# A change to a kernel

A Trainium2 kernel in raw Bass. Each change is traced through the code before it is run; then its result is given, and at the end why.

## The inputs

From the reference program:

~~~python
D_MODEL = 1024
BATCH = 1
SEQ = 256
DEPTH = 1
PLE_DIM = 256
HEAD_DIM = 64
FOX_HEADS = 8
RWKV_HEADS = 8
FOX_WIDTH = FOX_HEADS * HEAD_DIM
RWKV_WIDTH = RWKV_HEADS * HEAD_DIM
MIX_WIDTH = FOX_WIDTH + RWKV_WIDTH
Q_BLOCK = 128
DECAY_LORA = 64
ICLR_LORA = 64
GATE_LORA = 128
FOX_IN = 4 * FOX_WIDTH + FOX_HEADS
RWKV_IN = 3 * RWKV_WIDTH + DECAY_LORA + ICLR_LORA + GATE_LORA
IN_WIDTH = FOX_IN + RWKV_IN
FOX_SPLIT_IDX = (FOX_WIDTH, 2 * FOX_WIDTH, 3 * FOX_WIDTH, 4 * FOX_WIDTH)
RWKV_SPLIT_IDX = (RWKV_WIDTH, 2 * RWKV_WIDTH, 3 * RWKV_WIDTH,
                  3 * RWKV_WIDTH + DECAY_LORA, 3 * RWKV_WIDTH + DECAY_LORA + ICLR_LORA)
N_EXPERTS = 32
TOP_K = 4
EXPERT_FF = 1024
SWIGLU_LIMIT = 7.0
SWIGLU_ALPHA = 1.702
MOE_BLOCK = 256
NORM_EPS = 1e-6
GN_EPS = 64e-5
kernel_name = "fox_rwkv7_hybrid_moe_ple_block"
~~~

The reference program's inputs, by name, type and shape:

~~~text
x: float32 [1, 256, 1024]
p: float32 [1, 1, 256, 256]
mix_norm: float32 [1, 1024]
w_in: float32 [1, 1024, 3848]
fox_f_bias: float32 [1, 8]
fox_q_norm: float32 [1, 64]
fox_k_norm: float32 [1, 64]
rwkv_mu: float32 [1, 1792]
rwkv_w0: float32 [1, 512]
rwkv_w2: float32 [1, 64, 512]
rwkv_a0: float32 [1, 512]
rwkv_a2: float32 [1, 64, 512]
rwkv_g2: float32 [1, 128, 512]
rwkv_k_k: float32 [1, 512]
rwkv_k_a: float32 [1, 512]
rwkv_r_k: float32 [1, 8, 64]
rwkv_ln_w: float32 [1, 512]
rwkv_ln_b: float32 [1, 512]
w_out: float32 [1, 1024, 1024]
moe_norm: float32 [1, 1024]
w_router: float32 [1, 1024, 32]
b_router: float32 [1, 32]
w_gu: float32 [1, 32, 1024, 2048]
b_gu: float32 [1, 32, 2048]
w_down: float32 [1, 32, 1024, 1024]
b_down: float32 [1, 32, 1024]
ple_norm: float32 [1, 1024]
w_ple_gate: float32 [1, 1024, 1024]
w_ple_proj: float32 [1, 256, 1024]
final_norm: float32 [1024]
~~~

## The kernel

This version passes the check below. Parts that the changes do not touch are left out, as marked.

~~~python
from contextlib import ExitStack
import concourse.bass as bass
from concourse import mybir
F32 = mybir.dt.float32
F16 = mybir.dt.float16
I32 = mybir.dt.int32
ALU = mybir.AluOpType
ACT = mybir.ActivationFunctionType
AX = mybir.AxisListType
P = 128
D = 1024
SEQ = 256
TB = SEQ // P
KD = D // P
PLE = 256
HD = 64
NHEAD = 8
NJ = NHEAD * HD // P
CH = 64
NC = SEQ // CH
NE = 32
# ... lines 22 to 29 left out
SLOTS = 64
NCH = SEQ // SLOTS
# ... lines 32 to 42 left out
Z_PIECE = [0] * 2 + [1] * 4 + [2] * 4 + [3] * 4 + [4] * 4 + [5] * 4 + [6] * 4
NZ = len(Z_PIECE)
N_SHIFT = 14
Z_DONE = [2, 6, 10, 14, 18, 22, 26, NZ + 3]
def layout(spec):
    at, out = 0, {}
    for name, n in spec:
        out[name] = (at, at + n)
        at += n
# ... lines 52 to 106 stand in the diff
        mixv += [f"s{n}"]
    elif kind in ("x", "y"):
        mixa += [f"{kind}{n}"]
DVE_STEPS = (["init", "hn0", "hn1"] + [f"hT{k}" for k in range(0, KD, 2)]
             + [f"sh{n}" for n in range(6)] + ["ksq", "scan"] + [f"sh{n}" for n in range(6, 10)] + ["kmax", "kk", "bprod"]
             + [f"sh{n}" for n in range(10, 14)] + ["tildes"]
             + mixv + ["wr", "cent", "vsq", "mix", "xo00", "xo01", "half0", "T00", "xo10", "half1", "T01", "xo11",
                       "sel0", "sel1", "rt", "top", "gr", "rr", "rrT", "valid", "oh", "tabs"])
ACT_STEPS = (["ssq0", "rstd0", "ssq1", "rstd1"] + [f"hT{k}" for k in range(1, KD, 2)]
# ... lines 116 to 118 left out
def fox_rwkv7_moe_ple(nc, t, out):
    with ExitStack() as ctx:
# ... lines 121 to 124 left out
        PS = ctx.enter_context(nc.psum_tensor("PS", [P, 8, 512], F32))
        PSF = PS[:, :, :].rearrange("p b n -> p (b n)")
        ring = sb("ring", [P, NSLOT, KD * PW])
        con = sb("con", [P, NCONST])
        prm = sb("prm", [P, NPARAM])
        xq = sb("xq", [P, TB * D])
        hT = sb("hT", [P, KD, SEQ])
        B = sb("B", [P, 15, D])
        FG = sb("FG", [P, NJ, SEQ])
        FV = sb("FV", [P, TB, FOXW])
        rz = sb("rz", [P, 4, SEQ + 4])
        LZ = sb("LZ", [P, 2, SEQ])
        lora = sb("lora", [P, 2 * FOXW])
        wff = sb("wff", [P, KD, NHEAD])
        wr = sb("wr", [P, KD, NE])
        brt = sb("brt", [P, NE])
        S = sb("S", [P, 2, NJ * HD])
        XU = sb("XU", [P, 2, NJ * HD])
        WC = sb("WC", [P, NJ * NC])
        col = sb("col", [P, 32])
        epsc = sb("epsc", [P, 4])
        EI = sb("EI", [1, 64], I32)
        RI = sb("RI", [P, IW, TB])
        GI = sb("GI", [P, IW, TB])
        bT = FG[:, :, :].rearrange("p a b -> p (a b)")[0:2 * NE, :]
        def c_(name):
            return con[:, CONST[name][0]:CONST[name][1]]
# ... lines 152 to 154 left out
        def flat(i):
            return B[:, PLACE[i], :]
# ... lines 157 to 160 left out
        def bank(b, w=512):
            return PS[:, b, 0:w]
        def banks16(b):
            return PSF[:, b * 512:b * 512 + 1024].rearrange("p (g c) -> p g c", g=16)
        def two(b):
            return PSF[:, b * 512:b * 512 + 1024]
        xs = xq[:, :].rearrange("p (b d) -> p b d", b=TB)
        QT = xq[:, 0:D].rearrange("p (j t) -> p j t", j=NJ)
        KT = xq[:, D:2 * D].rearrange("p (j t) -> p j t", j=NJ)
# ... lines 170 to 177 stand in the diff
        h2T = B[:, 12:14, :].rearrange("p a n -> p (a n)").rearrange("p (k t) -> p k t", k=KD)
        wgate = ring[:, 0:2, :]
        gfin = ring[:, 2, 0:D]
        gate, junk = ring[:, 3, 0:2 * D], ring[:, 4, :]
        wproj0 = hT[:, :, :].rearrange("p a b -> p (a b)")[:, 0:2 * PW].rearrange("p (k n) -> p k n", k=2)
        wproj1 = LZ[:, :, :].rearrange("p a b -> p (a b)"), lora[:, 0:PW]
        pTt = XU[:, :, :].rearrange("p a n -> p (a n)").rearrange("p (k t) -> p k t", k=2)
        ht2 = hT[:, :, :].rearrange("p a b -> p (a b)")
# ... lines 186 to 191 stand in the diff
        GTs = rzf[:, 512:768]
        OHB = rzf[0:2 * NE, 768:768 + SLOTS]
        ysb = B[:, 14, 0:512]
        Xg = B[:, 14, 512:1024]
# ... lines 196 to 203 stand in the diff
        SEL4 = lora[:, 2 * SEQ:3 * SEQ].rearrange("p (b n) -> p b n", b=TB)
        OH = lora[:, 768:768 + IW]
        EF = lora[:, 848:848 + IW]
        s_x = [sem(f"x{b}_landed") for b in range(TB)]
# ... lines 208 to 218 left out
        s_pe = sem("tensor_steps_done")
        s_dve = sem("vector_steps_done")
        s_act = sem("scalar_steps_done")
        s_vl = sem("vector_op_done")
# ... lines 223 to 245 left out
        pe_at = value(PE_STEPS)
        dve_at, act_at = value(DVE_STEPS), value(ACT_STEPS)
# ... lines 248 to 257 left out
        def finish(ins, who, name):
# ... lines 259 to 261 left out
            ins.then_inc(s, 1)
        block = ctx.enter_context(nc.Block())
        @block.sync
        def _(sp):
            for b in range(TB):
                sp.dma_start(xs[:, b, :], t["x"][:, b * D:(b + 1) * D]).then_inc(s_x[b], 16)
            sp.dma_start(con[:, :], t["con"]).then_inc(s_in, 16)
# ... lines 269 to 271 left out
            for n in range(NSLOT):
                piece(n, t[f"wz{n}"], ZP[n][1])
                if n == 0:
                    sp.dma_start(lora[:, :], t["lora"]).then_inc(s_aux, 16)
                    sp.dma_start(wff[:, :, :], t["wff"].rearrange("p (k n) -> p k n", k=KD)).then_inc(s_aux, 16)
# ... lines 277 to 280 left out
            def after(n):
                sp.wait_ge(s_pe, pe_at[f"z{n}"])
# ... lines 283 to 292 left out
            after(21)
            sp.dma_start(ring[:, 5, :], t["wo"][1]).then_inc(s_slot[5], 16)
            after(25)
# ... lines 296 to 307 stand in the diff
            sp.dma_start(pTt.rearrange("p k t -> p (k t)"), t["pT"]).then_inc(s_ple, 16)
            sp.wait_ge(s_dve, dve_at["mix"])
            sp.dma_start(extra[2], t["we"][1, 5]).then_inc(s_extra[2], 16)
            sp.wait_ge(s_pe, pe_at["xo10"])
            first_item(4)
            sp.wait_ge(s_pe, pe_at["xo11"])
# ... lines 314 to 354 left out
        def _(pe):
            def fin(mm, name):
                finish(mm, "pe", name)
            ident = c_("ident")
            blk = c_("blk")
            pe.wait_ge(s_in, 32)
            for b in range(TB):
                pe.wait_ge(s_dve, dve_at[f"hn{b}"])
                for k in range(KD):
                    mm = pe.transpose(PS[:, k, b * P:(b + 1) * P], hn[:, b, k * P:(k + 1) * P], ident)
                    if b == TB - 1:
                        fin(mm, f"hT{k}")
            pe.wait_ge(s_act, act_at[f"hT{KD - 1}"])
            pe.wait_ge(s_dve, dve_at[f"hT{KD - 2}"])
# ... lines 369 to 378 stand in the diff
                    pe.wait_ge(s_slot[piece % NSLOT], 16 * (piece // NSLOT + 1))
                if n == NZ:
                    pe.wait_ge(s_aux, 64)
                width = ZP[piece][1]
                w = ring[:, piece % NSLOT, 0:KD * width].rearrange("p (k c) -> p k c", k=KD)
                at = (n - Z_PIECE.index(piece)) * P if n < NZ else 0
# ... lines 385 to 396 stand in the diff
                for j in range(NJ):
                    mm = pe.matmul(PS[:, b0 + j // 2, (j % 2) * SEQ:(j % 2 + 1) * SEQ], blk, src[:, j, :],
                                   start=True, stop=True)
# ... lines 400 to 402 left out
            pe.wait_ge(s_act, act_at["lz"])
# ... lines 404 to 412 left out
            pe.wait_ge(s_act, act_at["swaa"])
# ... lines 414 to 419 left out
            def per_head(b0, lhs, rhs, n=CH):
                for g in range(16):
                    for h2 in range(2):
                        rows = slice(64 * h2, 64 * h2 + 64)
# ... lines 424 to 426 left out
            def eye(rows, g):
# ... lines 428 to 430 left out
            for n in range(10, 18):
                if n == 16:
                    pe.wait_ge(s_dve, dve_at["sh13"])
                    pe.wait_ge(s_act, act_at["g"])
# ... lines 435 to 437 left out
            pe.wait_ge(s_act, act_at["nk"])
# ... lines 439 to 441 left out
            def matrices(kind):
# ... lines 443 to 445 left out
                elif kind == "kp":
                    pe.wait_ge(s_act, act_at["vp"])
                    fin(per_head(4, blocks(1), eye), "kp0")
                elif kind == "ma":
                    pe.wait_ge(s_act, act_at["kp"])
                    fin(per_head(4, blocks(4), ar, 2 * CH), "ma0")
                elif kind == "mk":
                    pe.wait_ge(s_dve, dve_at["at"])
                    fin(per_head(4, blocks(1), ar, 2 * CH), "mk0")
                elif kind == "aa":
                    pe.wait_ge(s_dve, dve_at["mk"])
# ... lines 457 to 466 stand in the diff
                    pe.wait_ge(s_dve, dve_at[f"tt{k - 1}" if k > 1 else "mq1"])
                    fin(per_head(4, blocks(1), blocks(8)), f"q{k}")
                elif kind == "t":
                    pe.wait_ge(s_act, act_at[f"q{k}"])
                    fin(per_head(6, blocks(14), blocks(4)), f"t{k}")
# ... lines 472 to 510 stand in the diff
                    return lambda rows, g, j: b16(i)[rows, g, :]
                def of(x, s):
                    return lambda rows, g, j: x[rows, s, j * 64:(j + 1) * 64]
                def ar_(s):
                    return lambda rows, g, j: AR[rows, g, s, :]
                if kind == "x":
                    if c == 0:
# ... lines 518 to 534 stand in the diff
                    z(n, halves=(0,))
                elif kind == "z":
                    z(n, halves=(1,) if ("zh", n) in MIX_ORDER else (0, 1))
# ... lines 538 to 547 stand in the diff
                for k in ks:
                    mm = pe.matmul(bank(2 * q + b), mixT[:, k, b * P:(b + 1) * P], w[:, k, :],
                                   start=(k == 0), stop=(k == KD - 1))
                return mm
# ... lines 552 to 558 stand in the diff
            sums(6, b4(1), "var")
            pe.wait_ge(s_slot[5], 32)
            w_out(0, 1, fox)
# ... lines 562 to 585 left out
            pe.wait_ge(s_act, act_at["T10"])
            logits(1, fox)
            pe.wait_ge(s_act, act_at["T11"])
# ... lines 589 to 609 left out
            def overflow_rows():
                pe.wait_ge(s_act, act_at["pp2"])
# ... lines 612 to 624 left out
            def overflow_tables():
                pe.wait_ge(s_dve, dve_at["oh"])
                pe.wait_ge(s_act, act_at["grT"])
# ... lines 628 to 635 left out
            def start_sums():
                pe.wait_ge(s_bd, 16)
                for b in range(TB):
                    for q in range(2):
                        rows = slice(NE * (2 * q + b), NE * (2 * q + b) + NE)
# ... lines 641 to 654 left out
            def scatter():
                for b in range(TB):
                    for q in range(2):
                        rows = slice(64 * q, 64 * q + 64)
# ... lines 659 to 661 left out
            def scatter_last():
                for b in range(TB):
                    for q in range(2):
                        rows = slice(64 * q, 64 * q + 64)
# ... lines 666 to 772 left out
        def _(act):
            chain = [0]
            def link(ins):
                chain[0] += 1
                ins.then_inc(s_al, 1)
                act.wait_ge(s_al, chain[0])
            def fin(ins, name):
                finish(ins, "act", name)
            def pe_done(name):
                act.wait_ge(s_pe, pe_at[name])
            eps = epsc[:, 0:1]
# ... lines 784 to 788 left out
            for b in range(TB):
                act.wait_ge(s_x[b], 16)
                fin(act.activation(hT[:, 4 * b:4 * b + 4, :].rearrange("p a b -> p (a b)"), xs[:, b, :], ACT.Square,
                                   accum_out=col[:, b:b + 1]), f"ssq{b}")
                act.wait_ge(s_act, act_at[f"ssq{b}"])
# ... lines 794 to 799 left out
            def z(n):
                pe_done(f"z{n}")
                if n < N_SHIFT:
                    if n >= 4:
                        act.wait_ge(s_dve, dve_at[f"sh{n - 4}"])
                    fin(act.activation(rz[:, n % 4, 1:SEQ + 1], bank(n % 4, SEQ), ACT.Copy), f"z{n}")
                elif n < 18:
                    fin(act.activation(QT[:, n - 14, :], bank(n % 4, SEQ), ACT.Copy), f"z{n}")
                elif n < 22:
                    fin(act.activation(KT[:, n - 18, :], bank(n % 4, SEQ), ACT.Copy), f"z{n}")
# ... lines 810 to 820 stand in the diff
            act.activation(LZ[0:64, 0, :], LZ[0:64, 0, :], ACT.Tanh)
            fin(act.activation(LZ[:, 1, :], LZ[:, 1, :], ACT.Sigmoid), "lz")
            z(6)
            pe_done("uwua")
            for j in range(NJ):
                cols = slice((j % 2) * SEQ, (j % 2 + 1) * SEQ)
                act.activation(b4(3)[:, j, :], PS[:, 4 + j // 2, cols], ACT.Sigmoid, bias=p_("w0", j))
                ins = act.activation(b4(4)[:, j, :], PS[:, 6 + j // 2, cols], ACT.Sigmoid, bias=p_("a0", j))
# ... lines 829 to 844 left out
            fin(act.activation(flat(3), two(4), ACT.Copy), "vp")
            def rsqrt(dst, src, eps_col):
                link(act.activation(dst, src, ACT.Ln, bias=eps_col, scale=1.0 / HD))
                return act.activation(dst, dst, ACT.Exp, scale=-0.5)
# ... lines 849 to 893 stand in the diff
            def squares_x(b, q):
                act.wait_ge(s_dve, dve_at[f"xo{b}{q}"])
                spare = (ysb, Xg, xT, rzf[:, 0:512])[2 * b + q]
                fin(act.activation(spare, xs[:, b, 512 * q:512 * q + 512],
                                   ACT.Square, accum_out=col[:, 2 * b + q:2 * b + q + 1]), f"sq{b}{q}")
# ... lines 899 to 902 left out
            def rms(b):
                act.wait_ge(s_dve, dve_at[f"half{b}"])
                act.wait_ge(s_act, act_at[f"sq{b}1"])
# ... lines 906 to 915 left out
            for b in range(TB):
                ins = act.activation(R[:, 4 + b, :], LG[:, b, 0:NE], ACT.Exp, bias=col[:, 10 + b:11 + b])
# ... lines 918 to 921 left out
            def gathered(n):
                act.wait_ge(s_gath, n)
                act.activation(Xg, bank(6), ACT.Copy).then_inc(s_xg, 1)
            projected(0)
            act.wait_ge(s_act, act_at["pp0"])
# ... lines 927 to 931 left out
            def item(i, last=False):
                act.wait_ge(s_glu, i + 1)
                act.activation(e_s, e_g, ACT.Sigmoid, scale=SALPHA).then_inc(s_sig, 1)
                act.wait_ge(s_atp, i + 1)
                act.activation(aT, bank(7), ACT.Copy).then_inc(s_aT, 1)
# ... lines 937 to 939 left out
                act.activation(ysb, bank(4), ACT.Copy).then_inc(s_ysb, 1)
# ... lines 941 to 950 left out
            def transposed(b):
                act.wait_ge(s_tpe, tpe_at[f"t{b}1"])
                for k in range(4, KD):
                    ins = act.activation(hT[:, k, b * P:(b + 1) * P], PS[:, 5, (k - 4) * P:(k - 3) * P], ACT.Copy,
                                         scale=p_("ple", k))
# ... lines 956 to 959 left out
            def root(name, dst, ss, bias):
                fin_t(act.activation(dst, ss, ACT.Ln, bias=bias, scale=1.0 / D), f"ln{name}")
                act.wait_ge(s_tact, tact_at[f"ln{name}"])
# ... lines 963 to 1002 left out
        def _(v):
            chain = [0]
            def link(ins):
                chain[0] += 1
                ins.then_inc(s_vl, 1)
                v.wait_ge(s_vl, chain[0])
            def fin(ins, name):
                finish(ins, "dve", name)
                v.wait_ge(s_dve, dve_at[name])
            def pe_done(name):
                v.wait_ge(s_pe, pe_at[name])
            def act_done(name):
                v.wait_ge(s_act, act_at[name])
            def tt(o, a, b, op):
                return v.tensor_tensor(o, a, b, op)
# ... lines 1018 to 1040 left out
            for j in range(NJ):
                ins = v.tensor_scalar(b4(6)[:, j, :], b4(1)[:, j, :], p_("k_k", j), None, ALU.mult)
# ... lines 1043 to 1045 left out
            for j in range(NJ):
                ins = v.tensor_tensor_scan(b4(8)[:, j, :], c_("reset"), b4(3)[:, j, :], 0.0, ALU.mult, ALU.add)
# ... lines 1048 to 1055 left out
            for j in range(NJ):
                ins = v.tensor_scalar(b4(10)[:, j, :], b4(4)[:, j, :], -1.0, p_("k_a", j), ALU.add, ALU.mult)
# ... lines 1058 to 1060 left out
            for j in range(NJ):
                ins = v.scalar_tensor_tensor(out=b4(7)[:, j, :], in0=b4(0)[:, j, :], scalar=p_("r_k", j),
# ... lines 1063 to 1075 left out
            fin(tt(flat(0), two(6), flat(2), ALU.mult), "tildes")
            def blocks4():
                return PSF[:, 2048:4096].rearrange("p (g s c) -> p g s c", g=16, s=2)
            def normalise(off, name, scale, step):
                link(tt(xq[:, off:off + D], xq[:, off:off + D], rzf, ALU.mult))
                fin(v.tensor_scalar(xq[:, off:off + D], xq[:, off:off + D], p_(name), scale, ALU.mult, ALU.mult), step)
            def mask_level(k):
# ... lines 1083 to 1121 stand in the diff
                    pe_done("ma0")
                    tt(b16(9), blocks4()[:, :, 0, :], bc("strictT"), ALU.mult)
                    fin(tt(b16(12), blocks4()[:, :, 1, :], bc("inclT"), ALU.mult), "at")
                elif kind == "mk":
                    pe_done("mk0")
                    tt(b16(2), blocks4()[:, :, 0, :], bc("strictT"), ALU.mult)
                    fin(tt(b16(13), blocks4()[:, :, 1, :], bc("inclT"), ALU.mult), "mk")
                elif kind == "aa":
# ... lines 1130 to 1137 left out
                elif kind == "t":
                    pe_done(f"t{n}")
                    fin(tt(flat(8), two(6), flat(8), ALU.add), f"t{n}")
                elif kind == "tt":
                    pe_done(f"tt{n}")
# ... lines 1143 to 1177 stand in the diff
            v.wait_ge(s_aux, 64)
            a = PARAM["moe"][0]
            fin(tt(wr[:, :, :], wr[:, :, :], prm[:, a:a + KD].unsqueeze(2).to_broadcast([P, KD, NE]), ALU.mult), "wr")
            pe_done("mean")
            v.memset(LG[:, :, NE:36], PAD)
            fin(v.scalar_tensor_tensor(out=flat(8), in0=two(4), scalar=-1.0 / HD, in1=flat(8),
                                       op0=ALU.mult, op1=ALU.add), "cent")
            fin(tt(flat(1), flat(8), flat(8), ALU.mult), "vsq")
            act_done("gsd")
            link(tt(flat(8), flat(8), flat(1), ALU.mult))
            for j in range(NJ):
                ins = v.tensor_scalar(b4(8)[:, j, :], b4(8)[:, j, :], p_("ln_w", j), p_("ln_b", j), ALU.mult, ALU.add)
# ... lines 1190 to 1204 left out
            SEL, EX, RT = R[:, 2:4, :], R[:, 4:6, :], R[:, 6:8, :]
# ... lines 1206 to 1226 left out
            def select(i):
                for b in range(TB):
                    ins = v.tensor_scalar(PM[:, b, :], c_("iota_s")[:, 0:SLOTS], tab(RI, i, b), col[:, 4 + b:5 + b],
                                          ALU.is_equal, ALU.mult)
                ins.then_inc(s_sel, 1)
            def one_hot(i):
                e = float(i) if isinstance(i, int) else EF[0:2 * NE, bass.ds(i, 1)]
                v.tensor_scalar(OHB, c_("eval")[0:2 * NE, 0:SLOTS], e, None, ALU.is_equal).then_inc(s_ohb, 1)
# ... lines 1235 to 1244 left out
            for b in range(TB):
                ins = v.tensor_scalar(PM[:, b, :], c_("iota_s")[:, 0:SLOTS], RT[:, b, 0:1], col[:, 4 + b:5 + b],
                                      ALU.is_equal, ALU.mult)
            ins.then_inc(s_sel, 1)
# ... lines 1249 to 1254 left out
            for b in range(TB):
                ins = v.tensor_scalar(EX[:, b, :], EX[:, b, :], col[:, 16 + b:17 + b], None, ALU.mult)
            link(ins)
            v.tensor_copy(GI[:, 0:NE, :].rearrange("p e b -> p b e"), EX)
            for b in range(TB):
                v.tensor_copy(RR[:, 8 + 4 * b:12 + 4 * b, :], EX[:, b, :].unsqueeze(1).to_broadcast([P, NCH, NE]))
                ins = v.tensor_copy(SEL4[:, b, :].rearrange("p (c e) -> p c e", c=NCH),
                                    SEL[:, b, :].unsqueeze(1).to_broadcast([P, NCH, NE]))
            fin(ins, "gr")
            for b in range(TB):
                ins = tt(RR[:, 4 * b:4 * b + 4, :], RT[:, b, :].unsqueeze(1).to_broadcast([P, NCH, NE]),
# ... lines 1266 to 1285 left out
            def item(i, first=False, last=False):
# ... lines 1287 to 1297 left out
                v.tensor_scalar(e_g, bank(6), LIMIT, None, ALU.min).then_inc(s_glu, 1)
# ... lines 1299 to 1305 left out
                v.tensor_scalar(e_l, bank(7), LIMIT, -LIMIT, ALU.min, ALU.max).then_inc(s_vl, 1)
# ... lines 1307 to 1312 left out
                v.tensor_copy(GTs, PS[:, 5, 0:SEQ]).then_inc(s_gt, 1)
# ... lines 1314 to 1373 left out
            fin_t(v.scalar_tensor_tensor(out=gate[:, 0:256], in0=last, scalar=1.0, in1=last, op0=ALU.mult, op1=ALU.mult,
                                         accum_out=col[:, 24:25]), "sq4")
# ... lines 1376 to 1378 left out
def constants(np):
    con = np.zeros((P, NCONST), np.float32)
    def put(name, a):
        con[:, CONST[name][0]:CONST[name][1]] = a
    p, f = np.arange(P)[:, None], np.arange(P)[None, :]
    s, t = (p % CH), np.arange(CH)[None, :]
    put("ident", p == f)
    put("blk", p // HD == f // HD)
    put("inclT", s <= t)
    put("strictT", s < t)
    for k in range(6):
# ... lines 1390 to 1397 stand in the diff
    put("iota_s", FAR + np.arange(2 * SLOTS)[None, :] % SLOTS)
    h = np.arange(NHEAD)[None, :]
    put("delta", (p % 64 == h) | (p % 64 == h + 32))
    put("iota_i", np.arange(IW)[None, :])
    c = p // NE
    put("thr", np.where(c == 0, -1, SLOTS * c))
    put("eval", p % NE)
# ... lines 1405 to 1426 left out
                    ("qn", np.tile(a["fox_q_norm"][0], 2)[:, None]), ("kn", np.tile(a["fox_k_norm"][0], 2)[:, None])]:
# ... lines 1428 to 1454 left out
~~~

## The check

Each version is built for the chip and then run in the instruction-level simulator with its race detector on. The run must end, and the outputs must be finite and agree with the reference within bounds. A version can fail by a data race, a semaphore race, a deadlock, NaN or inf, wrong values, a read of memory that it has not written, or a refusal by the build. The simulator fills memory that was never written with NaN and refuses most reads of bytes that still belong to an earlier tile. The race detector takes semaphore waits and drains, with what follows from them, as order. Queue order serves between TensorE's matmuls and transposes, except in the row-tile case below; on another engine it does not order a compute instruction's write after an earlier compute instruction's read, whatever the distance. It also counts as data races, when nothing orders them, two engines on one PSUM bank and 32-partition quadrant, reads included; two matmuls from different row tiles of one tiling mode into one bank and quadrant; and two Pool instructions in which different Q7 cores both read or both write the same 16 partitions, the cores being counted from each operand's start partition. A wait on an engine's compute instruction covers its earlier compute instructions. Most reads of SBUF or PSUM bytes last written under another tensor's name are refused, padding included.

## Change 1, to the kernel above

~~~diff
--- before.py
+++ after.py
@@ -52,55 +52,51 @@
     return out, at
 CONST, NCONST = layout([("ident", P), ("blk", P), ("inclT", CH), ("strictT", CH), ("m0", CH)]
                        + [(f"m{k}T", CH) for k in range(6)]
-                       + [("eye", CH), ("causal", 3 * P), ("reset", SEQ), ("tri", P), ("ones", SEQ),
+                       + [("eye", CH), ("causal", P), ("reset", SEQ), ("tri", P), ("ones", SEQ),
                           ("iota_s", 2 * SLOTS), ("delta", NHEAD), ("iota_i", IW), ("thr", 1), ("eval", P),
                           ("far", P)])
 PARAM, NPARAM = layout([("mix", KD), ("moe", KD), ("ple", KD), ("mu", N_SHIFT), ("w0", NJ), ("a0", NJ), ("k_k", NJ),
                         ("k_a", NJ), ("r_k", NJ), ("ln_w", NJ), ("ln_b", NJ), ("qn", 1), ("kn", 1), ("fb", 1)])
+NPAIR = NHEAD // 2
 LEVELS = range(1, 6)
-_heads = iter([("sc", 0), ("sc", 1)]
-              + [x for h in range(NHEAD) for x in [("pt", h), ("o", h)] + [("sc", h + 2)] * (h + 2 < NHEAD)])
-def take(n):
-    return [x for _, x in zip(range(n), _heads)]
+ASIDE = ("zh", "qsq", "ffa", "fc", "qn", "kn", "ffe", "qexp", "kexp", "fg")
 MIX_ORDER = [("z", 18), ("bp", 0), ("z", 19), ("kp", 0), ("z", 20), ("ma", 0), ("z", 21), ("mk", 0),
-             ("z", 22), ("aa", 0), ("z", 23), ("zh", 24), ("q", 1), ("z", 24), ("t", 1), ("tt", 1),
-             ("qss", 0), ("q", 2), ("t", 2), ("tt", 2), ("kss", 0), ("q", 3), ("zh", 25), ("t", 3), ("tt", 3),
-             ("z", 25), ("q", 4), ("zh", 26), ("t", 4), ("tt", 4), ("z", 26), ("q", 5), ("zh", 27), ("tt", 5),
-             ("z", 27), ("x", 0), ("zh", 28), ("u", 0), ("z", 28), ("d", 0)]
-MIX_ORDER += take(1) + [("y", 0)]
+             ("z", 22), ("aa", 0), ("z", 26), ("zh", 23), ("q", 1), ("z", 23), ("qsq", 0), ("ffa", 0), ("ffe", 0),
+             ("t", 1), ("tt", 1), ("fc", 0), ("qss", 0), ("q", 2), ("qexp", 0), ("zh", 24), ("t", 2), ("tt", 2), ("qn", 0),
+             ("z", 24), ("q", 3), ("zh", 25), ("t", 3), ("tt", 3), ("kss", 0), ("q", 4), ("kexp", 0), ("z", 25), ("fg", 0),
+             ("t", 4), ("tt", 4), ("kn", 0), ("zh", 27), ("q", 5), ("z", 27), ("tt", 5), ("zh", 28), ("z", 28)]
+MIX_ORDER += [("x", 0), ("sc", 0), ("u", 0), ("sc", 1), ("d", 0), ("y", 0)]
 for _c in range(1, NC):
-    MIX_ORDER += take(1) + [("x", _c)] + take(1) + [("u", _c)] + take(2) + [("d", _c)] + take(1 + _c % 2)
-    MIX_ORDER += [("y", _c)] + take(2)
-MIX_ORDER += take(99)
+    MIX_ORDER += [("x", _c), ("pt", _c - 1), ("u", _c), ("o", _c - 1)] + [("sc", _c + 1), ("d", _c)] * (_c < NC - 1) + [("y", _c)]
+MIX_ORDER += [("pt", NPAIR - 1), ("o", NPAIR - 1)]
 PE_STEPS = ([f"hT{k}" for k in range(KD)] + ["z0", "z1"] + [f"z{n}" for n in range(2, 7)] + ["uwua"]
             + [f"z{n}" for n in range(7, 10)] + ["g", "ssk"] + [f"z{n}" for n in range(10, 16)] + ["vp0", "z16", "z17", "bn"])
-PE_STEPS += [f"{kind}{n}" for kind, n in MIX_ORDER if kind != "zh"]
+PE_STEPS += [f"{kind}{n}" for kind, n in MIX_ORDER if kind not in ASIDE]
 PE_STEPS += ["mean", "var", "xo00", "xo01", "T00", "xo10", "T01", "xo11", "T10", "lg0", "T11", "lg1", "pp0", "rank", "pp2",
              "rrT", "grT", "count", "pos", "ri", "gi", "ei"]
-ON_VECTOR = {"ma": ["at"], "mk": ["mk"], "aa": ["aa", "mq1"], "z": [], "bp": [], "kp": [],
-             "qss": ["qn", "ksqf"], "kss": ["kn"], "x": [], "y": []}
-ON_SCALAR = {"bp": ["bp"], "kp": ["kp"], "qss": ["qrs"], "kss": ["krs"]}
+ON_VECTOR = {"ma": ["at"], "mk": ["mk"], "aa": ["aa", "mq1"], "qsq": ["qsq"], "ffa": ["ffabs"], "fc": ["fc"],
+             "qn": ["qn", "ksqf"], "kn": ["kn"]}
+ON_SCALAR = {"bp": ["bp"], "kp": ["kp"], "qss": ["qln"], "kss": ["kln"], "qexp": ["qrs"], "kexp": ["krs"],
+             "ffe": ["ffe", "ffl"], "fg": ["fg"]}
 mixv, mixa = [], []
 for kind, n in MIX_ORDER:
     mixv += ON_VECTOR.get(kind, [])
     mixa += ON_SCALAR.get(kind, [])
     if kind == "z":
         mixa += [f"z{n}"]
-        mixv += ["qsq"] * (n == NZ - 3) + ["ffabs"] * (n == NZ) + ["fc", "ck0", "ck1"] * (n == NZ + 1)
-        mixa += ["ffe", "ffl", "fg"] * (n == NZ)
     elif kind == "q":
         mixv += [f"mq{n + 1}"] * (n < 5)
         mixa += [f"q{n}"]
     elif kind in ("t", "tt"):
         mixv += [f"{kind}{n}"]
     elif kind == "sc":
-        mixv += [f"mx{n}"] + [f"ck{n + 2}"] * (n + 2 < NHEAD)
+        mixv += [f"mx{n}"]
         mixa += [f"p{n}"]
     elif kind == "pt":
         mixv += [f"pr{n}"]
         mixa += [f"pt{n}"]
     elif kind == "o":
-        mixv += [f"o{n}"] * (n % 2)
+        mixv += [f"o{n}"]
     elif kind == "u":
         mixv += [f"u{n}"]
     elif kind == "d":
@@ -170,8 +166,8 @@
         hn = B[:, PLACE[0]:PLACE[0] + 2, :]
         AR = B[:, PLACE[10]:PLACE[10] + 2, :].rearrange("p a n -> p (a n)").rearrange("p (g s c) -> p g s c", g=16, s=2)
         rzf = rz[:, :, :].rearrange("p a b -> p (a b)")[:, 0:1024]
-        att = rz[:, :, :].rearrange("p a b -> p (a b)")[:, 0:768].rearrange("p (s n) -> p s n", s=2)
-        lzf = LZ[:, :, :].rearrange("p a b -> p (a b)")[:, 0:384]
+        att = [a[:, 0:768].rearrange("p (h n) -> p h n", h=2) for a in (rzf, lora)]
+        attT = flat(1)[:, 0:768]
         mixT = hT
         PP = B[:, 12:14, :]
         extra = [B[:, 4 * a:4 * a + 4, :].rearrange("p a n -> p (a n)") for a in range(NEXTRA)]
@@ -186,6 +182,9 @@
         bdn = con[:, CONST["blk"][0]:CONST["blk"][0] + D]
         e_g, e_s, e_l, e_act = (ht2[:, 512 * a:512 * a + 512] for a in range(4))
         fv2 = FV[:, :, :].rearrange("p a b -> p (a b)")
+        tmp8 = fv2[0:8, 0:768].rearrange("p (s t) -> p s t", s=3)
+        def z_bank(n):
+            return 2 if n == NZ + 2 else n % 4
         xT, aT = fv2[:, 0:512], fv2[:, 512:1024]
         PM = rzf[:, 0:TB * SLOTS].rearrange("p (b t) -> p b t", b=TB)
         PG = rzf[:, 128:128 + 2 * TB * SLOTS].rearrange("p (b t) -> p b t", b=TB)
@@ -196,8 +195,9 @@
         LG = S[:, 1, 0:72].rearrange("p (b e) -> p b e", b=TB)
         LGR = S[:, 1, 72:144].rearrange("p (b e) -> p b e", b=TB)
         TOP = S[:, 1, 144:160].rearrange("p (b n) -> p b n", b=TB)
-        CQ, CK, CKh = lora[:, 0:SEQ], lora[:, SEQ:2 * SEQ], lora[:, 2 * SEQ:3 * SEQ]
-        tmp8 = rzf[0:8, 0:768].rearrange("p (s t) -> p s t", s=3)
+        CK = LZ[:, :, :].rearrange("p a b -> p (a b)")[:, 0:3 * P]
+        SCORES = (6, 0, 6, 0)
+        STATE_X, STATE_U, STATE_D, STATE_Y = (4 * 512 + SEQ * n for n in range(4))
         R = S[:, 0, :].rearrange("p (s e) -> p s e", e=NE)
         RR = aT.rearrange("p (s e) -> p s e", e=NE)
         RRT, GRT = lora[:, 0:SEQ], lora[:, SEQ:2 * SEQ]
@@ -296,12 +296,12 @@
             first_item(0)
             after(NZ + 2)
             first_item(1)
-            sp.wait_ge(s_pe, pe_at[f"sc{NHEAD - 1}"])
+            sp.wait_ge(s_pe, pe_at[f"sc{NPAIR - 1}"])
             sp.dma_start(xq[:, :], t["x"]).then_inc(s_x2, 16)
             sp.wait_ge(s_pe, pe_at[f"y{NC - 1}"])
             for a in range(2):
                 sp.dma_start(extra[a], t["we"][1, 3 + a]).then_inc(s_extra[a], 16)
-            sp.wait_ge(s_dve, dve_at[f"o{NHEAD - 1}"])
+            sp.wait_ge(s_dve, dve_at[f"o{NPAIR - 1}"])
             sp.dma_start(bT, t["bT"]).then_inc(s_bt, 16)
             sp.wait_ge(s_pe, pe_at["var"])
             sp.dma_start(bdn, t["bdn"]).then_inc(s_bd, 16)
@@ -369,10 +369,11 @@
             def z(n, halves=(0, 1)):
                 if n >= 4 and 0 in halves:
                     pe.wait_ge(s_act, act_at[f"z{n - 4}"])
-                    if n == NZ - 1:
-                        pe.wait_ge(s_act, act_at["qrs"])
-                    elif n == NZ:
-                        pe.wait_ge(s_act, act_at["krs"])
+                    if n in (NZ - 2, NZ - 1):
+                        pe.wait_ge(s_act, act_at["qln"])
+                    elif n > NZ:
+                        pe.wait_ge(s_act, act_at["kln"])
+                        pe.wait_ge(s_act, act_at[f"z{NZ}"])
                 piece = Z_PIECE[n] if n < NZ else 7
                 first = n >= NZ or n == 0 or Z_PIECE[n - 1] != piece
                 if first and n != NZ:
@@ -385,12 +386,12 @@
                 for k in range(4 * halves[0], 4 * halves[-1] + 4):
                     flags = dict(start=(k == 0), stop=(k == KD - 1))
                     if n < NZ:
-                        mm = pe.matmul(bank(n % 4, SEQ), w[:, k, at:at + P], hT[:, k, :], **flags)
+                        mm = pe.matmul(bank(z_bank(n), SEQ), w[:, k, at:at + P], hT[:, k, :], **flags)
                     elif n == NZ:
-                        mm = pe.matmul(PS[0:NHEAD, n % 4, 0:SEQ], wff[:, k, :], hT[:, k, :], **flags)
+                        mm = pe.matmul(PS[0:NHEAD, z_bank(n), 0:SEQ], wff[:, k, :], hT[:, k, :], **flags)
                     else:
                         b = n - NZ - 1
-                        mm = pe.matmul(bank(n % 4), hT[:, k, b * P:(b + 1) * P], w[:, k, :], **flags)
+                        mm = pe.matmul(bank(z_bank(n)), hT[:, k, b * P:(b + 1) * P], w[:, k, :], **flags)
                 if 1 in halves:
                     fin(mm, f"z{n}")
             def sums(b0, src, name):
@@ -457,10 +458,12 @@
                     fin(per_head(4, lambda rows, g: AR[rows, g, 0, :], blocks(4)), "aa0")
                 elif kind == "qss":
                     pe.wait_ge(s_dve, dve_at["qsq"])
-                    pe.wait_ge(s_act, act_at[f"z{NZ - 2}"])
+                    pe.wait_ge(s_act, act_at["z21"])
                     sums(0, rzf.rearrange("p (j t) -> p j t", j=NJ), "qss0")
                 elif kind == "kss":
                     pe.wait_ge(s_dve, dve_at["ksqf"])
+                    pe.wait_ge(s_act, act_at[f"z{NZ}"])
+                    pe.wait_ge(s_act, act_at["z23"])
                     sums(2, rzf.rearrange("p (j t) -> p j t", j=NJ), "kss0")
             def level(kind, k):
                 if kind == "q":
@@ -472,39 +475,54 @@
                 else:
                     pe.wait_ge(s_act, act_at[f"q{k}"])
                     fin(per_head(4, blocks(4), blocks(14)), f"tt{k}")
-            def head(kind, h):
-                j, rows = h // 2, slice(64 * (h % 2), 64 * (h % 2) + 64)
-                dec = slice(rows.start, rows.start + 40)
+            def heads(kind, j):
+                both = [(2 * j + h2, slice(64 * h2, 64 * h2 + 64)) for h2 in range(2)]
                 if kind == "sc":
-                    pe.wait_ge(s_dve, dve_at[f"ck{h}"])
-                    if h == 0:
+                    b0 = SCORES[j]
+                    if j == 0:
+                        pe.wait_ge(s_dve, dve_at["fc"])
+                        pe.wait_ge(s_dve, dve_at["kn"])
+                        pe.wait_ge(s_dve, dve_at["t4"])
+                    elif j == 1:
+                        pe.wait_ge(s_act, act_at[f"z{NZ - 2}"])
+                        pe.wait_ge(s_act, act_at[f"z{NZ - 1}"])
+                    for h2, (h, rows) in enumerate(both):
+                        r = slice(rows.start, rows.start + 8)
+                        a = CONST["delta"][0] + h
+                        pe.matmul(PS[:, b0 + h2, 0:3 * P], con[r, a:a + 1].to_broadcast([8, P]), CK[r, :],
+                                  start=True, stop=False, skip_group_check=True)
+                    for b in range(TB):
+                        for h2, (h, rows) in enumerate(both):
+                            n = (b + 1) * P
+                            mm = pe.matmul(PS[:, b0 + h2, b * P:b * P + n], QT[rows, j, b * P:(b + 1) * P], KT[rows, j, 0:n],
+                                           start=False, stop=True, skip_group_check=True)
+                elif kind == "pt":
+                    pe.wait_ge(s_dve, dve_at[f"pr{j}"])
+                    if j == 0:
+                        pe.wait_ge(s_act, act_at[f"z{NZ + 1}"])
                         pe.wait_ge(s_act, act_at[f"z{NZ + 2}"])
-                    for b in range(TB):
-                        o = PS[:, h % 2, b * P:(2 * b + 1) * P]
-                        n = (b + 1) * P
-                        pe.matmul(o, QT[rows, j, b * P:(b + 1) * P], KT[rows, j, 0:n], start=True, stop=False)
-                        mm = pe.matmul(o, CQ[dec, b * P:(b + 1) * P], CKh[dec, 0:n], start=False, stop=True)
-                elif kind == "pt":
-                    pe.wait_ge(s_dve, dve_at[f"pr{h}"])
-                    for i in range(3):
-                        mm = pe.transpose(PS[:, 2, i * P:(i + 1) * P], att[:, h % 2, i * P:(i + 1) * P], ident)
+                    for h2 in range(2):
+                        for i in range(3):
+                            a = 3 * h2 + i
+                            mm = pe.transpose(PSF[:, 1024 + a * P:1024 + (a + 1) * P], att[j % 2][:, h2, i * P:(i + 1) * P], ident)
                 else:
-                    pe.wait_ge(s_act, act_at[f"pt{h}"])
-                    if h % 2 == 0 and h >= 2:
-                        pe.wait_ge(s_dve, dve_at[f"o{h - 1}"])
-                    v = slice(h * HD, (h + 1) * HD)
-                    pe.matmul(PS[rows, 3, 0:P], FV[:, 0, v], lzf[:, 0:P], start=True, stop=True)
-                    pe.matmul(PS[rows, 3, P:2 * P], FV[:, 0, v], lzf[:, P:2 * P], start=True, stop=False)
-                    mm = pe.matmul(PS[rows, 3, P:2 * P], FV[:, 1, v], lzf[:, 2 * P:3 * P], start=False, stop=True)
-                fin(mm, f"{kind}{h}")
+                    pe.wait_ge(s_act, act_at[f"pt{j}"])
+                    if j:
+                        pe.wait_ge(s_dve, dve_at[f"o{j - 1}"])
+                    for b, i in ((0, 0), (1, 1), (1, 2)):
+                        for h2, (h, rows) in enumerate(both):
+                            a = (3 * h2 + i) * P
+                            mm = pe.matmul(PS[rows, 3, SEQ + b * P:SEQ + (b + 1) * P], FV[:, max(0, i - 1), h * HD:(h + 1) * HD],
+                                           attT[:, a:a + P], start=(i < 2), stop=(i != 1))
+                fin(mm, f"{kind}{j}")
             def state(kind, c):
-                def both(b0, pairs):
+                def both(at, pairs):
                     for j in range(NJ):
                         g = j * NC + c
                         for i, (lhs, rhs) in enumerate(pairs):
                             for h2 in range(2):
                                 rows = slice(64 * h2, 64 * h2 + 64)
-                                mm = pe.matmul(PS[rows, b0, j * 64:(j + 1) * 64], lhs(rows, g, j), rhs(rows, g, j),
+                                mm = pe.matmul(PSF[rows, at + j * 64:at + (j + 1) * 64], lhs(rows, g, j), rhs(rows, g, j),
                                                start=(i == 0), stop=(i == len(pairs) - 1))
                     return mm
                 def blk_(i):
@@ -518,17 +536,17 @@
                         pe.wait_ge(s_dve, dve_at[f"tt{max(LEVELS)}"])
                     else:
                         pe.wait_ge(s_dve, dve_at[f"s{c - 1}"])
-                    mm = both(4, [(ar_(0), of(S, c % 2)), (blk_(2), blk_(3))])
+                    mm = both(STATE_X, [(ar_(0), of(S, c % 2)), (blk_(2), blk_(3))])
                 elif kind == "u":
                     pe.wait_ge(s_act, act_at[f"x{c}"])
-                    mm = both(5, [(blk_(14), of(XU, 0))])
+                    mm = both(STATE_U, [(blk_(14), of(XU, 0))])
                 elif kind == "d":
                     pe.wait_ge(s_dve, dve_at[f"u{c}"])
-                    mm = both(7, [(blk_(6), of(XU, 1)), (blk_(7), blk_(3))])
+                    mm = both(STATE_D, [(blk_(6), of(XU, 1)), (blk_(7), blk_(3))])
                 else:
                     if c:
                         pe.wait_ge(s_act, act_at[f"y{c - 1}"])
-                    mm = both(6, [(of(S, c % 2), ar_(1)), (of(XU, 1), blk_(12)), (blk_(3), blk_(13))])
+                    mm = both(STATE_Y, [(of(S, c % 2), ar_(1)), (of(XU, 1), blk_(12)), (blk_(3), blk_(13))])
                 fin(mm, f"{kind}{c}")
             for kind, n in MIX_ORDER:
                 if kind == "zh":
@@ -538,10 +556,10 @@
                 elif kind in ("q", "t", "tt"):
                     level(kind, n)
                 elif kind in ("sc", "pt", "o"):
-                    head(kind, n)
+                    heads(kind, n)
                 elif kind in ("x", "u", "d", "y"):
                     state(kind, n)
-                else:
+                elif kind not in ASIDE:
                     matrices(kind)
             def w_out(b, q, ks):
                 w = ring[:, 4 + q, :].rearrange("p (k c) -> p k c", k=KD)
@@ -552,7 +570,7 @@
             fox, rwkv = range(NJ), range(NJ, KD)
             pe.wait_ge(s_act, act_at[f"y{NC - 1}"])
             sums(4, b4(8), "mean")
-            pe.wait_ge(s_dve, dve_at[f"o{NHEAD - 1}"])
+            pe.wait_ge(s_dve, dve_at[f"o{NPAIR - 1}"])
             pe.wait_ge(s_slot[4], 32)
             w_out(0, 0, fox)
             pe.wait_ge(s_dve, dve_at["vsq"])
@@ -810,11 +828,11 @@
                 elif n < NZ:
                     fin(act.activation(FG[:, n - 22, :], bank(n % 4, SEQ), ACT.Copy), f"z{n}")
                 elif n == NZ:
-                    act.wait_ge(s_dve, dve_at["kn"])
-                    fin(act.activation(tmp8[:, 0, :], PS[0:NHEAD, n % 4, 0:SEQ], ACT.Identity,
+                    fin(act.activation(tmp8[:, 0, :], PS[0:NHEAD, z_bank(n), 0:SEQ], ACT.Identity,
                                        bias=p_("fb")[0:NHEAD, :]), f"z{n}")
                 else:
-                    fin(act.activation(FV[:, n - NZ - 1, :], bank(n % 4), ACT.Copy, scale=0.5), f"z{n}")
+                    act.wait_ge(s_dve, dve_at["fc"])
+                    fin(act.activation(FV[:, n - NZ - 1, :], bank(z_bank(n)), ACT.Copy, scale=0.5), f"z{n}")
             for n in range(6):
                 z(n)
             act.wait_ge(s_dve, dve_at["sh1"])
@@ -849,45 +867,50 @@
             for kind, n in MIX_ORDER:
                 if kind == "z":
                     z(n)
-                    if n == NZ:
-                        act.wait_ge(s_dve, dve_at["ffabs"])
-                        fin(act.activation(tmp8[:, 1, :], tmp8[:, 1, :], ACT.Exp, scale=-1.0), "ffe")
-                        act.wait_ge(s_act, act_at["ffe"])
-                        fin(act.activation(tmp8[:, 1, :], tmp8[:, 1, :], ACT.Ln, bias=1.0), "ffl")
-                        act.preload_act_table_set("exp_and_others")
-                        act.wait_ge(s_act, act_at[f"z{NZ - 1}"])
-                        fin(act.activation(FG[:, :, :], FG[:, :, :], ACT.Tanh, scale=0.5), "fg")
+                elif kind == "ffe":
+                    act.wait_ge(s_dve, dve_at["ffabs"])
+                    act.preload_act_table_set("exp_and_others")
+                    fin(act.activation(tmp8[:, 1, :], tmp8[:, 1, :], ACT.Exp, scale=-1.0), "ffe")
+                    act.wait_ge(s_act, act_at["ffe"])
+                    fin(act.activation(tmp8[:, 1, :], tmp8[:, 1, :], ACT.Ln, bias=1.0), "ffl")
+                elif kind == "fg":
+                    act.wait_ge(s_act, act_at[f"z{NZ - 1}"])
+                    fin(act.activation(FG[:, :, :], FG[:, :, :], ACT.Tanh, scale=0.5), "fg")
                 elif kind in ("bp", "kp"):
                     i, b0 = {"bp": (6, 6), "kp": (7, 4)}[kind]
                     pe_done(f"{kind}0")
                     fin(act.activation(flat(i), two(b0), ACT.Copy), kind)
-                elif kind == "qss":
-                    pe_done("qss0")
-                    fin(rsqrt(rzf, two(0), eps), "qrs")
-                elif kind == "kss":
-                    pe_done("kss0")
-                    fin(rsqrt(rzf, two(2), eps), "krs")
+                elif kind in ("qss", "kss"):
+                    pe_done(f"{kind}0")
+                    fin(act.activation(rzf, two(0 if kind == "qss" else 2), ACT.Ln, bias=eps, scale=1.0 / HD), f"{kind[0]}ln")
+                elif kind in ("qexp", "kexp"):
+                    act.preload_act_table_set("exp_and_others")
+                    act.wait_ge(s_act, act_at[f"{kind[0]}ln"])
+                    fin(act.activation(rzf, rzf, ACT.Exp, scale=-0.5), f"{kind[0]}rs")
                 elif kind == "q":
                     pe_done(f"q{n}")
                     fin(act.activation(flat(4), two(4), ACT.Copy), f"q{n}")
                 elif kind == "sc":
                     act.wait_ge(s_dve, dve_at[f"mx{n}"])
-                    a, m, u = att[:, n % 2, :], 22 + 2 * (n % 2), 26 + 2 * (n % 2)
-                    act.activation(a[:, 0:P], a[:, 0:P], ACT.Exp, bias=col[:, m:m + 1], accum_out=col[:, u:u + 1])
-                    fin(act.activation(a[:, P:3 * P], a[:, P:3 * P], ACT.Exp, bias=col[:, m + 1:m + 2],
-                                       accum_out=col[:, u + 1:u + 2]), f"p{n}")
+                    b0, m = SCORES[n], 16 * (n % 2)
+                    for h2 in range(2):
+                        act.activation(att[n % 2][:, h2, 0:P], PS[:, b0 + h2, 0:P], ACT.Exp,
+                                       bias=col[:, m + h2:m + h2 + 1], accum_out=col[:, m + 4 + h2:m + 5 + h2])
+                        ins = act.activation(att[n % 2][:, h2, P:3 * P], PS[:, b0 + h2, P:3 * P], ACT.Exp,
+                                             bias=col[:, m + 2 + h2:m + 3 + h2], accum_out=col[:, m + 6 + h2:m + 7 + h2])
+                    fin(ins, f"p{n}")
                 elif kind == "pt":
                     pe_done(f"pt{n}")
                     if n:
                         pe_done(f"o{n - 1}")
-                    fin(act.activation(lzf, PS[:, 2, 0:3 * P], ACT.Copy), f"pt{n}")
+                    fin(act.activation(attT, PSF[:, 1024:1024 + 6 * P], ACT.Copy), f"pt{n}")
                 elif kind == "x":
                     pe_done(f"x{n}")
-                    fin(act.activation(XU[:, 0, :], PS[:, 4, 0:256], ACT.Copy), f"x{n}")
+                    fin(act.activation(XU[:, 0, :], PSF[:, STATE_X:STATE_X + SEQ], ACT.Copy), f"x{n}")
                 elif kind == "y":
                     pe_done(f"y{n}")
                     fin(act.activation(b4(8)[:, :, n * CH:(n + 1) * CH],
-                                       PS[:, 6, 0:256].rearrange("p (j t) -> p j t", j=NJ), ACT.Copy), f"y{n}")
+                                       PSF[:, STATE_Y:STATE_Y + SEQ].rearrange("p (j t) -> p j t", j=NJ), ACT.Copy), f"y{n}")
             act.preload_act_table_set("natural_log_exp_and_others")
             pe_done("var")
             fin(rsqrt(flat(1), two(6), epsc[:, 1:2]), "gsd")
@@ -1083,39 +1106,26 @@
                 if k > 1:
                     pe_done(f"q{k - 1}")
                 fin(tt(b16(1), b16(9), bc(f"m{k}T"), ALU.mult), f"mq{k}")
-            def decay_rows(h):
-                if h >= 2:
-                    pe_done(f"sc{h - 2}")
-                a = CONST["delta"][0] + h
-                dec = slice(64 * (h % 2), 64 * (h % 2) + 40)
-                fin(v.tensor_scalar(CKh[dec, :], CK[dec, :], con[dec, a:a + 1], None, ALU.mult), f"ck{h}")
             for kind, n in MIX_ORDER:
-                if kind == "z" and n == NZ:
-                    link(v.memset(lora[:, 0:2 * SEQ], 0.0))
-                    for a in (0, 64):
-                        v.memset(CQ[a + 32:a + 40, :], 1.0)
-                        v.memset(CK[a:a + 8, :], 1.0)
+                if kind == "ffa":
                     act_done(f"z{NZ}")
                     link(v.tensor_scalar(tmp8[:, 1, :], tmp8[:, 0, :], -1.0, None, ALU.mult))
                     link(tt(tmp8[:, 1, :], tmp8[:, 0, :], tmp8[:, 1, :], ALU.max))
                     fin(v.tensor_scalar(tmp8[:, 2, :], tmp8[:, 0, :], 0.0, None, ALU.min), "ffabs")
-                elif kind == "z" and n == NZ - 3:
-                    act_done(f"z{n}")
+                elif kind == "qsq":
+                    act_done("z17")
                     fin(tt(rzf, xq[:, 0:D], xq[:, 0:D], ALU.mult), "qsq")
-                elif kind == "z" and n == NZ + 1:
+                elif kind == "fc":
                     act_done("ffl")
-                    link(tt(tmp8[:, 0, :], tmp8[:, 2, :], tmp8[:, 1, :], ALU.subtract))
-                    link(v.tensor_tensor_scan(CQ[0:8, :], c_("ones")[0:8, :], tmp8[:, 0, :], 0.0, ALU.mult, ALU.add))
-                    v.tensor_copy(CQ[64:72, :], CQ[0:8, :])
-                    v.tensor_scalar(CK[96:104, :], CQ[0:8, :], -1.0, None, ALU.mult)
-                    fin(v.tensor_scalar(CK[32:40, :], CQ[0:8, :], -1.0, None, ALU.mult), "fc")
-                    decay_rows(0)
-                    decay_rows(1)
-                elif kind == "qss":
+                    link(tt(tmp8[:, 0, :], tmp8[:, 1, :], tmp8[:, 2, :], ALU.subtract))
+                    link(v.tensor_tensor_scan(CK[0:8, P:3 * P], c_("ones")[0:8, :], tmp8[:, 0, :], 0.0, ALU.mult, ALU.add))
+                    link(v.tensor_copy(CK[0:8, 0:P], CK[0:8, P:2 * P]))
+                    fin(v.tensor_copy(CK[64:72, :], CK[0:8, :]), "fc")
+                elif kind == "qn":
                     act_done("qrs")
                     normalise(0, "qn", HD ** -0.5, "qn")
                     fin(tt(rzf, xq[:, D:2 * D], xq[:, D:2 * D], ALU.mult), "ksqf")
-                elif kind == "kss":
+                elif kind == "kn":
                     act_done("krs")
                     normalise(D, "kn", 1.0, "kn")
                 elif kind == "ma":
@@ -1143,35 +1153,32 @@
                     fin(tt(flat(14), two(4), flat(14), ALU.add), f"tt{n}")
                 elif kind == "sc":
                     pe_done(f"sc{n}")
-                    if n >= 2:
-                        pe_done(f"pt{n - 2}")
-                    a, m = att[:, n % 2, :], 22 + 2 * (n % 2)
-                    link(tt(a, PS[:, n % 2, 0:3 * P], c_("causal"), ALU.add))
-                    v.tensor_reduce(col[:, m:m + 1], a[:, 0:P], AX.X, ALU.max)
-                    link(v.tensor_reduce(col[:, m + 1:m + 2], a[:, P:3 * P], AX.X, ALU.max))
-                    fin(v.tensor_scalar(col[:, m:m + 2], col[:, m:m + 2], -1.0, None, ALU.mult), f"mx{n}")
-                    if n + 2 < NHEAD:
-                        decay_rows(n + 2)
+                    b0, m = SCORES[n], 16 * (n % 2)
+                    both = PS[:, b0:b0 + 2, 0:3 * P]
+                    diagonal = both.rearrange("p h (s n) -> p h s n", s=3)[:, :, 0:3:2, :]
+                    link(tt(diagonal, diagonal, c_("causal").unsqueeze(1).unsqueeze(1).to_broadcast([P, 2, 2, P]), ALU.add))
+                    v.tensor_reduce(col[:, m:m + 2], both[:, :, 0:P], AX.X, ALU.max, negate=True)
+                    fin(v.tensor_reduce(col[:, m + 2:m + 4], both[:, :, P:3 * P], AX.X, ALU.max, negate=True), f"mx{n}")
                 elif kind == "pt":
                     act_done(f"p{n}")
-                    a, u = att[:, n % 2, :], 26 + 2 * (n % 2)
-                    link(v.reciprocal(col[:, u:u + 2], col[:, u:u + 2]))
-                    v.tensor_scalar(a[:, 0:P], a[:, 0:P], col[:, u:u + 1], None, ALU.mult)
-                    fin(v.tensor_scalar(a[:, P:3 * P], a[:, P:3 * P], col[:, u + 1:u + 2], None, ALU.mult), f"pr{n}")
-                elif kind == "o" and n % 2:
+                    a, u = att[n % 2], 16 * (n % 2) + 4
+                    link(v.reciprocal(col[:, u:u + 4], col[:, u:u + 4]))
+                    tt(a[:, :, 0:P], a[:, :, 0:P], col[:, u:u + 2].unsqueeze(2).to_broadcast([P, 2, P]), ALU.mult)
+                    fin(tt(a[:, :, P:3 * P], a[:, :, P:3 * P], col[:, u + 2:u + 4].unsqueeze(2).to_broadcast([P, 2, 2 * P]),
+                           ALU.mult), f"pr{n}")
+                elif kind == "o":
                     pe_done(f"o{n}")
-                    j = n // 2
                     act_done("fg")
-                    fin(v.scalar_tensor_tensor(out=mixT[:, j, :], in0=FG[:, j, :], scalar=1.0, in1=PS[:, 3, 0:SEQ],
+                    fin(v.scalar_tensor_tensor(out=mixT[:, n, :], in0=FG[:, n, :], scalar=1.0, in1=PS[:, 3, SEQ:2 * SEQ],
                                                op0=ALU.add, op1=ALU.mult), f"o{n}")
                 elif kind == "u":
                     pe_done(f"u{n}")
-                    fin(v.tensor_copy(XU[:, 1, :], PS[:, 5, 0:256]), f"u{n}")
+                    fin(v.tensor_copy(XU[:, 1, :], PSF[:, STATE_U:STATE_U + SEQ]), f"u{n}")
                 elif kind == "d":
                     pe_done(f"d{n}")
                     if n:
                         pe_done(f"y{n - 1}")
-                    link(tt(S[:, (n + 1) % 2, :], PS[:, 7, 0:256], S[:, n % 2, :], ALU.add))
+                    link(tt(S[:, (n + 1) % 2, :], PSF[:, STATE_D:STATE_D + SEQ], S[:, n % 2, :], ALU.add))
                     nxt = S[:, (n + 1) % 2, :].rearrange("p (j n) -> p j n", j=NJ)
                     w = WC[:, :].rearrange("p (j c) -> p j c", j=NJ)[:, :, n:n + 1].to_broadcast([P, NJ, HD])
                     fin(tt(nxt, nxt, w, ALU.mult), f"s{n}")
@@ -1390,8 +1397,7 @@
         put(f"m{k}T", ((s ^ t) >> k == 1) & (t > s))
     put("m0", ((s ^ t) == 1) & (s > t))
     put("eye", s == t)
-    causal = np.where(f <= p, 0.0, -1e30)
-    put("causal", np.concatenate([causal, np.zeros((P, P)), causal], 1))
+    put("causal", np.where(f <= p, 0.0, -1e30))
     put("reset", np.broadcast_to(np.arange(SEQ)[None, :] % CH != 0, (P, SEQ)))
     put("tri", p < f)
     put("ones", 1.0)
~~~

### Trace

1. The diff, in order.
- Step lists: `causal` shrinks to P columns; heads become four pairs (`NPAIR`); `MIX_ORDER` moves z26 forward; `ASIDE` names steps PE skips.
- Buffers: `att` is `rzf` and `lora`; `attT` is `flat(1)`; `CK` moves to LZ; `tmp8` to FV; `z_bank(28)` is 2; `SCORES` is banks 6,7 and 0,1; `STATE_*` are four 256-column areas from PSF column 2048.
- SP: waits renamed to pair indices.
- PE: z waits, qss/kss waits, `heads`, `state` on the new offsets.
- ACT: FF, Ln/Exp, the exponentials and the x and y copies.
- DVE: fc, masks, maxima, normalising, o, u and s.
- Constants: `causal`.

2. The step lists. `NZ` is 2 + 6*4 = 26. PE, ACT and DVE all walk `MIX_ORDER`. z26 waits act z22, which precedes it. z24 waits z20 and `qln`, and `("qss", 0)` comes before `("zh", 24)`. z27 waits z23, `kln` and z26, and `("kss", 0)` comes before `("zh", 27)`. ACT z27 waits `fc`, which DVE reaches after `ffl`; `ffl` needs `ffabs`, which needs z26. No cycle appears.

3. z banks. z26 goes to bank 2 after z22 is copied out. `sums(0, ...)` for qss takes banks 0 and 1; its wait on z21 covers z20 too. `sums(2, ...)` for kss takes banks 2 and 3 and waits z26 and z23. z24 and z25 return to 0 and 1 after `qln`; z27 (bank 3) and z28 (bank 2) return after `kln`. These close.

4. FV and LZ. Does `tmp8` in FV meet the V copies? ACT has `act.wait_ge(s_dve, dve_at["fc"])` before writing FV, and `fc` is the last step using `tmp8`. `CK` rows 0:8 are written by the scan at columns P:3P, the copy fills 0:P, and rows 64:72 take a copy of all 384. `sc` reads exactly rows 0:8 or 64:72 after waiting `fc`, so no unwritten byte is read.

5. Score values. `tmp8[0]` becomes `tmp8[1]` minus `tmp8[2]`, i.e. ln(1+exp(-|x|)) - min(x,0), the negated log-sigmoid. Its running sum is the negated decay of the key; the query's term is constant in a row and falls out of the softmax. `delta` has a one at row h for column h, so the broadcast stationary selects row h of CK. The start matmul covers columns 0:384 and sets the bits; the next ones add at 0:128 and 128:384. Each head has its own bank, so the two row positions never share one. Maxima carry `negate=True` and serve as the bias. This holds.

6. Score banks. sc0 enters banks 6,7 after DVE `t4`; there is no `t5`. sc1 enters 0,1 after z24 and z25. Is sc2 safe over ACT's p0 reads of banks 6,7? PE's pt0 waits `pr0`, and DVE's `pr0` follows `act_done("p0")`; pt0 precedes sc2 on PE. The same holds for sc3 after pt1.

7. Transposes and o. Six transposes take PSF 1024:1792, bank 2 and columns 0:256 of bank 3; o takes columns 256:512 of bank 3. o_j waits act `pt_j`, so ACT's read of bank 3 is over. pt1 writes bank 3: is DVE's read for o0 over? pt1 waits `pr1`, and in `MIX_ORDER` o0 precedes pt1, so DVE finishes o0 first. ACT's copy of pt1 waits PE o0, so `attT` is not overwritten early. Closed.

8. State, bank 4. `STATE_X` is 2048:2304 and `STATE_U` is 2304:2560: both in bank 4. u_c waits act `x{c}`, so ACT's read of bank 4 has ended. x_{c+1} waits `s{c}`, which lies after DVE's `u{c}` copy. Bank 4 is ordered.

9. State, bank 5. `STATE_D` is 2560:2816 and `STATE_Y` is 2816:3072: both lie in bank 5, which spans 2560:3072. First trip: `MIX_ORDER` has `("d", 0), ("y", 0)`. PE's d0 waits `u0`, writes bank 5 and increments. DVE does `pe_done("d0")` and then reads `PSF[:, STATE_D:STATE_D + SEQ]`. PE's next step is y0, whose branch holds only

`if c: pe.wait_ge(s_act, act_at[f"y{c - 1}"])`

For c = 0 there is no wait. y0 writes bank 5 on rows 0:64 and 64:128, all four quadrants, while DVE's read of all 128 partitions is released by d0. Does another wait order them? y0's inputs are `S[:, 0]`, XU 1, AR and blocks; the wait for XU was `u0`, before d0. `s0` is first awaited on PE by x1, after y0. Nothing orders the read against y0's writes.

10. Middle trip, c = 1. The order is x1, pt0, u1, o0, sc2, d1, y1. y1 waits act `y0`, which says nothing of `s1`. DVE's read after d1 again meets y1 in bank 5. Also ACT's copy of y0 reads bank 5, and PE's d1 waits only `u1`. ACT's x1 and later steps follow y0 in ACT's stream, and u1 on PE waits act `x1`, so that read is covered. For c = 3 there is no d, so the last trip has no such pair.

11. Does different columns excuse it? The Trainium skill's PSUM page says two engines on one bank and quadrant collide even at disjoint columns. The check counts that as a data race, reads included.

12. Remaining operands. `tensor_tensor` on `diagonal` has one PSUM input and the constant in SBUF, and its fp32 writes go to PSUM legally. `col` uses 0:8 and 16:24, one set per parity; reuse at pair 2 follows `pr0`. The `negate` keyword is a builder matter that the printed lines do not decide.

13. Weighing. Steps 2 to 8 close. The y0 write against the DVE read of d0 in bank 5 is unordered on every schedule and recurs for c = 1 and 2. The forecast is a PSUM bank race reported by the race detector, ahead of any wrong value.

Verdict before the run: it fails with a data race (chance of passing: 4 in 100).

### Result

The version failed with a data race.

~~~text
PsumBankConflict: PSUM bank conflict (core 0): DVE READ(PS) and the earlier PE WRITE(PS) both use PSUM bank 5, partitions 0-31, and nothing orders them: the earlier instruction is PE instruction #991 and engine DVE is only synchronized with PE instructions through #968.
Prior Instruction I-1304 :  PE Matmult out=[dt.float32@PS_set+3008:[[4096, 64], [1, 64]]] in=[dt.float32@B_set+14080:[[15360, 64], [1, 64]], dt.float32@B_set+1792:[[15360, 64], [1, 64]]] start_tensor_calc=False stop_tensor_calc=True tile_size=(64, 64) tile_position=(0, 0) 
Current Instruction I-2734 : DVE TensorTensor wait:S[tensor_steps_done]>=68 out=[dt.float32@S_set+256:[[512, 128], [1, 256]]] in=[dt.float32@PS_set+2560:[[4096, 128], [1, 256]], dt.float32@S_set:[[512, 128], [1, 256]]] op=AluOpType.add  update:S[vector_op_done]++1
~~~

## Trying a fix

Steps 9 and 10: PE #991 writes PS+3008, inside `STATE_Y`; DVE, synchronized through #968, reads `STATE_D` at 2560. y must await `s{c}`. The same slip: dropping d3 left y3 without a wait on `u3` for `XU[:, 1]`, so it needs that wait.

~~~diff
--- before.py
+++ after.py
@@ -547,4 +547,5 @@
                     if c:
                         pe.wait_ge(s_act, act_at[f"y{c - 1}"])
+                    pe.wait_ge(s_dve, dve_at[f"s{c}" if c < NC - 1 else f"u{c}"])
                     mm = both(STATE_Y, [(of(S, c % 2), ar_(1)), (of(XU, 1), blk_(12)), (blk_(3), blk_(13))])
                 fin(mm, f"{kind}{c}")
~~~

For c = 0 to 2, `s{c}` follows DVE's bank 5 read, and y{c} starts after it; y3 starts after `u3` has filled XU. No cycle arises: DVE needs only d{c}, y{c-1} and earlier steps before `s{c}`, and `u3` precedes y3 in every stream. No memory is added. The remaining risk is a fault hidden behind this one, in left-out loads into reused buffers or in the score arithmetic. Chance of passing: 86 in 100.

The patched version passed the check.

The run confirms the patch under the check; it was not run on a chip. It cures the bank 5 fault and gives up the overlap of y{c} with the whole of `s{c}`, the multiply by `w` included. "`u3` precedes y3 in every stream" is false: only PE has both, and the order needed comes from the new wait. No run tested the `u3` half alone.

## Why change 1 failed

The deciding rule, in the check and the message, is bank and quadrant, not bytes. The Trainium skill's PSUM page says the same of hardware: a PE write and a VectorE read overlapping there raise an error, even at disjoint columns, and the read mostly returns wrong data. A run on the chip can go wrong too. The kernel before the change put d in bank 7 and y in bank 6, so no wait was needed.

The trace in hindsight. The forecast was right, and step 9 decided it. One detail of step 1 is false: `ASIDE` does not name only steps that PE skips, since for `zh` PE runs `z(n, halves=(0,))` and the step is only left out of `PE_STEPS`. Nothing later rests on it.

Step 10 stopped short at the last trip: before the change d3 stood on PE ahead of y3 and waited `u3`. In the failing version the PE waits before y3, act `y2` among them, do not reach `u3`, so DVE's copy into XU 1 is unordered with y3's read (not run as a fault). The patched version waits `u3` there and `s{c}` on the other trips. Step 12 left `negate` to the builder; the result settles it, since the build went through.

To carry over. When PSUM results are repacked, recompute which bank each falls in and check that any two accesses by different engines to one bank and 32-partition quadrant are ordered, in whichever direction, reads against reads included, even at other columns. When a step is dropped, list the waits that its neighbours on the queue drew from it.
